# A change to a kernel

A Trainium2 kernel in raw Bass for eight cores. Each change is traced through the code before it is run; then its result is given, and at the end why.

## The inputs

From the reference program:

~~~python
D_MODEL = 1024
BATCH = 2
SEQ = 8192
DEPTH = 2
N_MIXERS = 2
CONV_WIDTH = 31
POOL_WINDOWS = (2, 4, 8, 16)
N_POOL_GROUPS = len(POOL_WINDOWS)
POOL_GROUP_DIM = D_MODEL // N_POOL_GROUPS
D_FF = ((8 * D_MODEL // 3 + 255) // 256) * 256
N_ADA = 6
EPS = 1e-6
N_CONV_LAYERS = (DEPTH + 1) // 2
N_POOL_LAYERS = DEPTH // 2
def setup_inputs(seed: int = 0) -> dict:
    key = jax.random.key(seed)
    ks = iter(jax.random.split(key, 32))
    D, F = D_MODEL, D_FF
    nrm = lambda shape, s: jax.random.normal(next(ks), shape, jnp.float32) * s
    return {
        "x": nrm((BATCH, SEQ, D), 1.0),
        "c": nrm((BATCH, D), 1.0),
        "ada_w": nrm((DEPTH, D, N_ADA * D), 0.5 * D ** -0.5),
        "ada_b": nrm((DEPTH, N_ADA * D), 0.01),
        "norm_mix_g": 1.0 + nrm((DEPTH, D), 0.02),
        "norm_ffn_g": 1.0 + nrm((DEPTH, D), 0.02),
        "conv_w1": nrm((N_CONV_LAYERS, D, 2 * D), D ** -0.5),
        "conv_b1": nrm((N_CONV_LAYERS, 2 * D), 0.01),
        "conv_wdw": nrm((N_CONV_LAYERS, CONV_WIDTH, D), CONV_WIDTH ** -0.5),
        "conv_bdw": nrm((N_CONV_LAYERS, D), 0.01),
        "conv_ln_g": 1.0 + nrm((N_CONV_LAYERS, D), 0.02),
        "conv_ln_b": nrm((N_CONV_LAYERS, D), 0.01),
        "conv_w2": nrm((N_CONV_LAYERS, D, D), D ** -0.5),
        "conv_b2": nrm((N_CONV_LAYERS, D), 0.01),
        "pool_w": nrm((N_POOL_LAYERS, N_POOL_GROUPS, POOL_GROUP_DIM, POOL_GROUP_DIM), POOL_GROUP_DIM ** -0.5),
        "pool_ls": 1.0 + nrm((N_POOL_LAYERS, D), 0.02),
        "ffn_w_gate": nrm((DEPTH, D, F), D ** -0.5),
        "ffn_w_up": nrm((DEPTH, D, F), D ** -0.5),
        "ffn_w_down": nrm((DEPTH, F, D), F ** -0.5),
        "final_g": 1.0 + nrm((D,), 0.02),
    }
~~~

## The kernel

This version passes the check below. Parts that the changes do not touch are left out, as marked.

~~~python
import numpy as np
import contextlib
import concourse.bass as bass
import concourse.mybir as mybir
from concourse.bass_utils import run_bass_kernel_spmd
F32 = mybir.dt.float32
BF16 = mybir.dt.bfloat16
U8 = mybir.dt.uint8
AF = mybir.ActivationFunctionType
ALU = mybir.AluOpType
DSIZE = {F32: 4, BF16: 2, U8: 1}
D = 1024
NCH = 8
# ... lines 14 to 16 left out
TOK = 2048
PH = 8
HB = 6
NB = HB + TOK // PH
NT = NB * PH
TB0 = [0, 54, 106, 158, 210]
TNB = [54, 52, 52, 52, 52]
NTL = len(TB0)
TILES = list(range(NTL))
SKIP = {"a1": 0, "a3": 4, "f0": 4, "pm": 4, "f1": 6, "fin": 6}
NG = 8
# ... lines 28 to 34 left out
ADA_BLK = 512
N_ADA_BLK = 6 * D // ADA_BLK
POOL_W = (2, 4, 8, 16)
QB = [12, 13, 13, 13, 13]
# ... lines 39 to 46 left out
class Ev:
    def __init__(self, sem, keys, step=1):
        self.sem = sem
        self.at = {k: step * (i + 1) for i, k in enumerate(keys)}
def blocks(k, j):
    lo = SKIP[k] if j == 0 else 0
    return TB0[j] + lo, TNB[j] - lo
def ncols(k, j):
    return PH * blocks(k, j)[1]
def spread(groups, steps):
    out, s = [], 0
    for g in range(groups):
        k = -(-(steps - s) // (groups - g))
# ... lines 60 to 66 stand in the diff
    for n, (t, lo, hi) in enumerate([(base, 0, 1)] + list(tracks)):
        w = [(PE_LEN if n == 0 else CHAIN_LEN).get(s[0], 0) for s in t]
        total, at = max(1, sum(w)), 0
        for s, v in zip(t, w):
            out.append((lo + (hi - lo) * (at + (v / 2 if n == 0 else 0)) / total, n, s))
            at += v
    return [s for _, _, s in sorted(out, key=lambda v: v[:2])]
def sq(k, j):
    return [("sq", k, j, c) for c in range(NCH)]
def norm(k, j):
    return [("st", k, j), ("rt", k, j), ("rc", k, j)] + [("sc", k, j, c) for c in range(NCH)]
# ... lines 78 to 84 left out
def ffn_unit(unit, before, k=None):
    dn = [("dn",) + before + (do,) for do in range(NCH)] if before else []
    dn = with_squares(dn, k, before[2]) if k else dn
    if not unit:
        return dn
    out = []
    for fi, share in enumerate(spread(PIECES[unit[1]][1], len(dn))):
# ... lines 92 to 109 stand in the diff
    after = {i: [] for i in range(len(base))}
    for c, at in enumerate(((1, 2), (3, 4), (5, 6), (8, 9), (10, 11), (13, 14), (18, 19))):
        for g in range(NG):
            after[at[g // 4]].append(("conv", c, g))
    for c, at in ((2, 3), (3, 5), (4, 7), (5, 10), (6, 12), (7, 15)):
        for q in range(4):
            after[at + q // 2].append(("cm", c, q))
# ... lines 117 to 132 stand in the diff
        if 2 <= k < NTL + 2:
            out += norm("f0", k - 2)[:2]
            tracks.append((norm("f0", k - 2)[2:], 0, 0.45))
        if k < NTL:
# ... lines 137 to 144 stand in the diff
            tracks.append(([("wt", 0, 2)], 0, 1))
        pw2 = with_squares([("pw2", k - 1, do) for do in range(NCH)], "f0", k - 1) if 1 <= k <= NTL else []
        u = ffn_unit(units[k - 3], units[k - 4] if k >= 4 else None) if k >= 3 else []
        base = weave(u, (pw2, 0.1, 1)) if u else pw2
        out += weave(base, *tracks) if base else [s for t in tracks for s in t[0]]
    before = units[-1]
# ... lines 151 to 164 left out
    for u, unit in enumerate(units):
        k = "pm" if before[:2] == (0, NP - 1) else None
        steps = ffn_unit(unit, before, k)
# ... lines 168 to 171 left out
        if 0 <= u - 3 < NTL:
            qs = [("q", u - 3, i, h) for i in range(-1 if u == 3 else 0, 4) for h in range(2)]
            mix = with_squares([("mix", u - 3, co) for co in range(NCH)], "f1", u - 3)
# ... lines 175 to 182 left out
        before = unit
# ... lines 184 to 199 left out
def build_nc():
    nc = bass.Bass("TRN2", target_bir_lowering=False)
    x_d = nc.dram_tensor("x", [128, NCH, NT], F32, kind="ExternalInput").ap()
    pv_d = nc.dram_tensor("pv", [128, NPV], F32, kind="ExternalInput").ap()
    adaw_d = nc.dram_tensor("adaw", [2, N_ADA_BLK, 128, NCH * ADA_BLK], F32, kind="ExternalInput").ap()
    w1_d = nc.dram_tensor("w1", [4, 128, NCH * 512], F32, kind="ExternalInput").ap()
    wv_d = nc.dram_tensor("wv", [128, NCH * TAP * PH], F32, kind="ExternalInput").ap()
    w2_d = nc.dram_tensor("w2", [128, NCH * D], F32, kind="ExternalInput").ap()
# ... lines 208 to 213 left out
    with contextlib.ExitStack() as st:
        SB_BYTES = 212480
        sb = st.enter_context(nc.sbuf_tensor("sb", [128, SB_BYTES], U8))
        ps = st.enter_context(nc.psum_tensor("ps", [128, 4096], F32))
        cur = [0]
        def carve(nbytes):
            a = cur[0]
            cur[0] = a + (nbytes + 63) // 64 * 64
            assert cur[0] <= SB_BYTES, ("SBUF overflow", cur[0])
            return a
        def view(off, shape, dt):
            n = int(np.prod(shape)) * DSIZE[dt]
            a = sb[:, off:off + n].bitcast(dt)
            if len(shape) == 2:
                a = a.rearrange("p (a b) -> p a b", a=shape[0])
            elif len(shape) == 3:
                a = a.rearrange("p (a b c) -> p a b c", a=shape[0], b=shape[1])
            return a
# ... lines 232 to 243 stand in the diff
        RS = [view(carve(NMAX * 4), [NMAX], F32) for _ in range(2)]
        TB = [view(carve(NMAX * 4), [NMAX], F32) for _ in range(2)]
        SG = [view(carve(NMAX * 4), [NMAX], F32) for _ in range(2)]
        SLOT = 3 * NCH * NF * 128 * 2
# ... lines 248 to 258 stand in the diff
        CM = [view(CM_off + i * TAP * 256, [TAP, 16, PH], BF16) for i in range(2)]
        UP_off = CM_off + 2 * TAP * 256
        UP = [view(UP_off + i * NG * NB * 2, [NG, NB], BF16) for i in range(3)]
        SQ1 = view(UP_off + NG * NB * 2, [NCH, NMAX], BF16)
        assert UP_off + 3 * NG * NB * 2 <= R_off + 2 * SLOT + 320
        slot_off = [HA_off, R_off + SLOT, R_off]
        ring = []
        for b in slot_off:
            ring.append((view(b, [NCH, NF * 128], BF16),
                         view(b + NCH * NF * 128 * 2, [NCH, NF * 128], BF16),
                         view(b + 2 * NCH * NF * 128 * 2, [NF, D], BF16)))
        P_off = slot_off[1]
        PW = view(P_off, [4, 2, 256], BF16)
        BAND = view(P_off + 4096, [4, BANDC], BF16)
        Q = [view(P_off + 4096 + 3520 + i * D * 2, [D], BF16) for i in range(5)]
        SQP = view(P_off + 4096 + 3520 + 5 * D * 2, [NCH, 416], BF16)
# ... lines 275 to 280 stand in the diff
        WV = view(Z_off, [NCH * TAP, PH], BF16)
        PSB = [ps[:, b * 512:(b + 1) * 512] for b in range(8)]
        def pv(name, i=0, n=1):
            return PVS[:, PV[name] + i: PV[name] + i + n]
        def mod_vec(L, v):
            return MOD[:, L, v * 8:(v + 1) * 8]
        def xv(k, j, c):
            t = X[:, c, PH * TB0[j]:PH * (TB0[j] + TNB[j])].rearrange("p (s b) -> p s b", s=PH)
            return t[:, :, TNB[j] - blocks(k, j)[1]:]
        def uv(k, j, c):
            b0, nb = blocks(k, j)
            return UV[:, c, :, b0:b0 + nb]
        ALL = order()
        def of(*kinds):
            return [s for s in ALL if s[0] in kinds]
        PAIR = of("pw1", "g")
# ... lines 297 to 307 stand in the diff
        for s in of("g"):
            if s[1:4] not in UNITS:
                UNITS.append(s[1:4])
        UNIT_I = {u: i for i, u in enumerate(UNITS)}
        RING = [(L, p) for L in (0, 1) for p in range(NP)]
        def sem(name):
            return st.enter_context(nc.semaphore(name))
        d_pv = sem("d_pv")
        d_x = [sem("d_x%d" % j) for j in TILES]
        d_ada4 = [sem("d_ada4_%d" % i) for i in range(4)]
        d_ada = sem("d_ada")
        d_wv = sem("d_wv")
        d_w1 = [sem("d_w1_%d" % i) for i in range(4)]
        d_w2 = [sem("d_w2_%d" % i) for i in range(2)]
        d_pw = sem("d_pw")
        d_up = [sem("d_up%d" % i) for i in range(3)]
        d_v = [sem("d_v%d" % i) for i in range(3)]
# ... lines 325 to 330 stand in the diff
        pe_u = Ev(sem("pe_u"), of("u"))
        pe_out = Ev(sem("pe_out"), OUT)
        pe_q = Ev(sem("pe_q"), of("q"))
        act_csil = Ev(sem("act_csil"), [0])
        act_sq = Ev(sem("act_sq"), of("sq"))
        act_mean = Ev(sem("act_mean"), TILES)
        act_rt = Ev(sem("act_rt"), of("rt"))
        act_tb = Ev(sem("act_tb"), TBS)
        act_sg = Ev(sem("act_sg"), PAIR)
        act_v = Ev(sem("act_v"), of("conv"))
        act_xb = Ev(sem("act_xb"), of("xb"))
# ... lines 342 to 347 stand in the diff
        dve_cen = Ev(sem("dve_cen"), of("ln"))
        dve_tb = Ev(sem("dve_tb"), TBS)
        dve_u = Ev(sem("dve_u"), of("pw1"))
        dve_mask = Ev(sem("dve_mask"), of("mask"))
        dve_cm = Ev(sem("dve_cm"), of("cm"))
        dve_x = Ev(sem("dve_x"), of("pw2", "dn", "mix"))
        dve_z = Ev(sem("dve_z"), of("u"))
        dve_y = Ev(sem("dve_y"), of("y"))
# ... lines 356 to 359 left out
        def sq_buf(k):
            return {"a1": SQ1, "a3": SQA, "pm": SQP}.get(k, SQF)
        def rs_buf(k):
# ... lines 363 to 368 stand in the diff
        def out_bank(s):
            return PSB[6 + OUT_I[s] % 2]
        def part(j, i):
# ... lines 372 to 383 left out
        with nc.Block() as block:
            @block.sync
            def _(e):
                def up_load(c):
                    e.wait_ge(dve_u.sem, dve_u.at["pw1", c, NTL - 1])
                    e.wait_ge(dve_mask.sem, dve_mask.at["mask", c])
                    if c == 0:
                        e.wait_ge(pe_stat.sem, pe_stat.at["st", "a1", NTL - 1])
                    if c >= 3:
                        e.wait_ge(d_v[c % 3], 16 * NG * (c // 3))
                    for g in range(NG):
                        e.dma_start(out=UP[c % 3][:, g, :],
                                    in_=UV[16 * g:16 * (g + 1), c].rearrange("p s b -> p (s b)")).then_inc(d_up[c % 3], 16)
                def v_store(c):
                    for g in range(NG):
                        e.wait_ge(act_v.sem, act_v.at["conv", c, g])
                        if g == 0:
                            e.wait_ge(d_up[c % 3], 16 * NG * (c // 3 + 1))
                        e.dma_start(out=UV[16 * g:16 * (g + 1), c, :, 4:NB], in_=UP[c % 3][:, g, 4:NB]).then_inc(d_v[c % 3], 16)
# ... lines 403 to 409 stand in the diff
                    e.dma_start(out=X[:, :, a:b], in_=x_d[:, :, a:b]).then_inc(d_x[j], 16)
                up_load(0)
                for c in range(1, NCH):
                    up_load(c)
                    v_store(c - 1)
                v_store(NCH - 1)
# ... lines 416 to 429 stand in the diff
                    L, b = divmod(i, N_ADA_BLK)
                    src = adaw_d[L, b].rearrange("p (k c) -> p k c", k=NCH)
# ... lines 432 to 446 stand in the diff
                    e.dma_start(out=W2[:, a * h:a * (h + 1), :],
                                in_=w2_d[:, a * h * D:a * (h + 1) * D].rearrange("p (k c) -> p k c", k=a)).then_inc(d_w2[h], 16)
                def weights(L, p):
# ... lines 450 to 453 left out
                    if r == 0:
                        e.wait_ge(pe_pw1.sem, pe_pw1.at["pw1", NCH - 1, NTL - 1])
                    elif r == 1:
                        for c in range(NCH - 3, NCH):
                            e.wait_ge(d_v[c % 3], 16 * NG * (c // 3 + 1))
                        e.wait_ge(pe_out.sem, pe_out.at["conv", NCH - 1, NG - 1])
                    elif r == 2:
                        e.wait_ge(pe_out.sem, pe_out.at["pw2", NTL - 1, NCH - 1])
                        e.wait_ge(pe_stat.sem, pe_stat.at["st", "a3", NTL - 1])
                    elif r == 7:
                        e.wait_ge(pe_out.sem, pe_out.at["mix", NTL - 1, NCH - 1])
                        e.wait_ge(pe_stat.sem, pe_stat.at["st", "pm", NTL - 1])
                    else:
                        e.wait_ge(pe_out.sem, pe_out.at[("dn",) + RING[r - 3] + (NTL - 1, NCH - 1)])
                    off = NCH * 128 * f0
                    e.dma_start(out=g[:, :, :nf * 128],
                                in_=wg_d[L, :, off:off + NCH * nf * 128].rearrange("p (k c) -> p k c", k=NCH)).then_inc(d_rg[0][s], 16)
                    e.dma_start(out=u[:, :, :nf * 128],
# ... lines 472 to 490 stand in the diff
                    elif s[0] == "w2":
                        w2(s[1])
                    elif s[0] == "wt":
                        weights(s[1], s[2])
                    elif s[0] == "pool":
                        e.wait_ge(pe_out.sem, pe_out.at["dn", 0, NP - 2, NTL - 1, NCH - 1])
# ... lines 497 to 499 left out
            def _(e):
# ... lines 501 to 516 left out
                def one_free(s):
                    i = ONE_I[s]
                    if i:
# ... lines 520 to 525 stand in the diff
                            e.wait_ge(dve_var.sem, dve_var.at[t[2], 1])
                def zero_free(s):
                    i = ZERO_I[s]
                    if i:
# ... lines 530 to 534 left out
                        else:
                            e.wait_ge(act_rt.sem, act_rt.at[("rt",) + t[1:]])
                def mods(s):
                    i = s[1]
                    if i < 4:
                        e.wait_ge(d_ada4[i], 16)
                        w = ADA4[i]
# ... lines 542 to 558 stand in the diff
                        for c in range(NCH):
                            e.wait_ge(act_sq.sem, act_sq.at["sq", k, j, c])
                            e.matmul(cols(PSB[0], n), ONESD, uv(k, j, c), start=c == 0, stop=c == NCH - 1)
                    bank = PSB[1] if k == "a3" else PSB[0]
                    for c in range(NCH):
                        e.wait_ge(act_sq.sem, act_sq.at["sq", k, j, c])
                        m = e.matmul(bank[:, :n], ONESD, sq_buf(k)[:, c, :n], start=c == 0, stop=c == NCH - 1)
                    m.then_inc(pe_stat.sem, 1)
                def pw1(s):
# ... lines 568 to 574 stand in the diff
                    pair_free(s)
# ... lines 576 to 582 stand in the diff
                        m = e.matmul(pg[:, :n], w[:, kc, 256 + jj * 128:256 + (jj + 1) * 128], HA[:, kc, a:a + n],
                                     start=kc == 0, stop=kc == NCH - 1)
                    m.then_inc(pe_pw1.sem, 1)
                def conv(s):
# ... lines 587 to 596 left out
                def pw2(s):
# ... lines 598 to 603 left out
                    for kc in range(NCH):
                        if do == 0:
                            e.wait_ge(act_tb.sem, act_tb.at["ln", j, kc])
# ... lines 607 to 609 left out
                def gate(s):
# ... lines 611 to 616 left out
                    for kc in range(NCH):
                        if p == 0 and fi == 0:
                            e.wait_ge(act_tb.sem, act_tb.at["sc", k, j, kc])
# ... lines 620 to 646 left out
                def q(s):
# ... lines 648 to 655 left out
                    for g in (2 * h, 2 * h + 1):
                        for kc in range(2):
                            if i <= 0:
                                e.wait_ge(act_tb.sem, act_tb.at["sc", "pm", j, 2 * g + kc])
# ... lines 660 to 662 left out
                def mix(s):
# ... lines 664 to 679 left out
                                     band_past(j, i, g).rearrange("p (s b) -> p s b", s=PH), start=False, stop=True)
                    m.then_inc(pe_out.sem, 1)
# ... lines 682 to 687 stand in the diff
                        pw1(s)
                    elif s[0] == "conv":
                        conv(s)
                    elif s[0] == "pw2":
                        pw2(s)
# ... lines 693 to 703 left out
            def _(e):
                def square(s):
                    _, k, j, c = s
                    n = ncols(k, j)
                    if c == 0:
# ... lines 709 to 712 left out
                        if k == "a1":
                            e.wait_ge(d_x[j], 16)
                        if k == "a3" and j == 0:
                            e.wait_ge(pe_out.sem, pe_out.at["conv", NCH - 1, NG - 1])
                        if k == "f0" and j == 0:
                            e.wait_ge(pe_pw1.sem, pe_pw1.at["pw1", NCH - 1, NTL - 1])
                        if k == "pm" and j == 0:
                            e.wait_ge(pe_out.sem, pe_out.at["dn", 0, NP - 2, NTL - 1, NCH - 1])
                    if k == "a3":
                        e.wait_ge(d_v[c % 3], 16 * NG * (c // 3 + 1))
                    if k == "f0":
                        e.wait_ge(dve_x.sem, dve_x.at["pw2", j, c])
                    if k == "pm":
                        e.wait_ge(dve_x.sem, dve_x.at["dn", 0, NP - 1, j, c])
                    if k == "f1":
                        e.wait_ge(dve_x.sem, dve_x.at["mix", j, c])
                    if k == "fin":
                        e.wait_ge(dve_x.sem, dve_x.at["dn", 1, NP - 1, j, c])
                    src = uv(k, j, c) if k == "a3" else xv(k, j, c)
                    e.activation(cols(sq_buf(k)[:, c], n), src, AF.Square).then_inc(act_sq.sem, 1)
                def root(s):
                    _, k, j = s
                    n = ncols(k, j)
                    rs = rs_buf(k)
                    same = [t for t in of("rt") if rs_buf(t[1]) is rs]
                    i = same.index(s)
                    e.wait_ge(pe_stat.sem, pe_stat.at["st", k, j])
                    if i:
# ... lines 741 to 746 stand in the diff
                        e.copy(MEAN[:, :n], PSB[0][:, :n]).then_inc(act_mean.sem, 1)
                        e.wait_ge(dve_var.sem, dve_var.at[j, 1])
                        e.activation(rs[:, :n], rs[:, :n], AF.Sqrt, bias=EPSB[:, 0:1]).then_inc(act_rt.sem, 1)
                    else:
                        e.activation(rs[:, :n], PSB[0][:, :n], AF.Sqrt, bias=EPSB[:, 0:1]).then_inc(act_rt.sem, 1)
                def normed(s):
# ... lines 753 to 765 stand in the diff
                        a = 0
                        if j == 0:
                            a = PH * 2
                            e.activation(cols(HM[:, c], a), src[:, :, 0:2], AF.Identity, bias=sh[:, c:c + 1],
                                         scale=gm[:, c:c + 1])
                            src = src[:, :, 2:]
                        src = src.rearrange("p s (i b) -> p s i b", i=4)
                        dst = HM[:, c, a:a + 4 * PH * QB[j]].rearrange("p (i s b) -> p s i b", i=4, s=PH)
                    e.activation(dst, src, AF.Identity, bias=sh[:, c:c + 1], scale=gm[:, c:c + 1]).then_inc(act_tb.sem, 1)
                def ln(s):
                    _, j, c = s
                    n = ncols("a3", j)
                    e.wait_ge(dve_tb.sem, dve_tb.at[s])
                    e.activation(uv("a3", j, c), cols(TB[TBS_I[s] % 2], n), AF.Silu, bias=pv("lnb", c),
                                 scale=pv("lng", c)).then_inc(act_tb.sem, 1)
# ... lines 781 to 789 left out
                def sigmoid(s):
                    _, oc, j = s
# ... lines 792 to 798 stand in the diff
                    e.wait_ge(pe_g.sem, pe_g.at[s])
                    e.activation(sg[:, :n], pair_banks(s)[0][:, :n], AF.Silu).then_inc(act_sg.sem, 1)
                def conv(s):
                    _, c, g = s
                    n = NB - 4
                    e.wait_ge(pe_out.sem, pe_out.at[s])
                    e.activation(UP[c % 3][:, g, 4:NB], out_bank(s)[:, :n], AF.Identity,
                                 bias=pv("bdw", c * NG + g)).then_inc(act_v.sem, 1)
                def x_bias(s):
# ... lines 808 to 814 stand in the diff
                    _, rows, buf = part(j, i)
                    e.wait_ge(pe_q.sem, pe_q.at[s])
                    if j:
                        e.wait_ge(pe_out.sem, pe_out.at["mix", j - 1, NCH - 1])
                    e.copy(buf[:rows, h * 512:(h + 1) * 512], PSB[1 - h][:rows, :]).then_inc(act_q.sem, 1)
                e.wait_ge(d_pv, 16)
                e.activation(CSIL, pv("c", 0, 8), AF.Silu).then_inc(act_csil.sem, 1)
                e.wait_ge(dve_const.sem, 3)
                for s in ALL:
                    if s[0] == "sq":
# ... lines 825 to 833 stand in the diff
                            e.wait_ge(dve_der.sem, dve_der.at[1, "gf"])
                        normed(s)
                    elif s[0] == "ln":
                        ln(s)
                    elif s[0] == "pw1":
# ... lines 839 to 848 left out
            def _(e):
                def mod(s):
                    L, b = divmod(s[1], N_ADA_BLK)
                    e.wait_ge(pe_mod.sem, pe_mod.at[s])
                    e.tensor_tensor(MOD[:, L, 4 * b:4 * b + 4], PSB[1][:, 0:4], pv("adab", L * 48 + 4 * b, 4),
# ... lines 854 to 862 stand in the diff
                        e.tensor_scalar(DER[:, L, 1, :], mod_vec(L, 2), 1.0, None, ALU.add).then_inc(dve_der.sem, 1)
                        e.wait_ge(dve_der.sem, dve_der.at[L, "gm"])
                        e.tensor_tensor(DER[:, L, 2, :], DER[:, L, 1, :], pv("b2" if L == 0 else "pls", 0, 8),
                                        ALU.mult).then_inc(dve_der.sem, 1)
                    elif which == "ffn":
                        e.scalar_tensor_tensor(DER[:, L, 3, :], mod_vec(L, 4), 1.0, pv("nfg", L * 8, 8), ALU.add,
# ... lines 869 to 874 stand in the diff
                    rs = rs_buf(k)
                    if k == "a3":
                        e.wait_ge(act_mean.sem, act_mean.at[j])
                        e.tensor_tensor(rs[:, :n], MEAN[:, :n], MEAN[:, :n], ALU.mult).then_inc(dve_var.sem, 1)
                        e.wait_ge(dve_var.sem, dve_var.at[j, 0])
                        e.tensor_tensor(rs[:, :n], PSB[1][:, :n], rs[:, :n], ALU.subtract).then_inc(dve_var.sem, 1)
                    e.wait_ge(act_rt.sem, act_rt.at[s])
                    e.reciprocal(rs[:, :n // 2], rs[:, :n // 2])
                def recip_rest(s):
# ... lines 884 to 886 left out
                    e.reciprocal(rs[:, n // 2:n], rs[:, n // 2:n]).then_inc(dve_rs.sem, 1)
                def tb_free(s):
                    i = TBS_I[s]
                    if i >= 2:
                        e.wait_ge(act_tb.sem, act_tb.at[TBS[i - 2]])
                    return TB[i % 2]
                def scaled(s):
                    _, k, j, c = s
                    n = ncols(k, j)
                    if c == 0:
# ... lines 897 to 902 stand in the diff
                    if c == 0:
                        e.wait_ge(dve_rs.sem, dve_rs.at["rc", "a3", j])
                    tb = tb_free(s)
                    e.tensor_tensor(cols(tb, n), uv("a3", j, c), cols(MEAN, n), ALU.subtract).then_inc(dve_cen.sem, 1)
                    e.wait_ge(dve_cen.sem, dve_cen.at[s])
                    e.tensor_tensor(tb[:, :n], tb[:, :n], rs_buf("a3")[:, :n], ALU.mult).then_inc(dve_tb.sem, 1)
                def glu(s):
# ... lines 910 to 916 stand in the diff
                    e.wait_ge(dve_u.sem, dve_u.at["pw1", c, 0])
                    e.tensor_scalar(UV[:, c, :, 0:HB], UV[:, c, :, 0:HB], pv("mask"), None, ALU.mult).then_inc(dve_mask.sem, 1)
                def conv_matrices(s):
# ... lines 920 to 923 left out
                    if c >= 2:
                        e.wait_ge(pe_out.sem, pe_out.at["conv", c - 2, NG - 1])
                    w = WV[:, c * TAP + q * n:c * TAP + (q + 1) * n, :]
                    e.tensor_tensor(CM[c % 2][:, q * n:(q + 1) * n],
                                    w.rearrange("p a (o r) -> p a o r", o=1).to_broadcast([128, n, 16, PH]),
                                    EQ.rearrange("p (o c r) -> p o c r", o=1, r=1).to_broadcast([128, n, 16, PH]),
                                    ALU.mult).then_inc(dve_cm.sem, 1)
                def product(s):
# ... lines 932 to 938 left out
                    e.wait_ge(act_sg.sem, act_sg.at[g])
                    e.tensor_tensor(z[:, fi, :n], pair_banks(s)[1][:, :n], SG[PAIR_I[g] % 2][:, :n],
                                    ALU.mult).then_inc(dve_z.sem, 1)
                def update(s, k, j, c, gate):
                    n = ncols(k, j)
                    e.wait_ge(pe_out.sem, pe_out.at[s])
                    e.scalar_tensor_tensor(xv(k, j, c), cols(out_bank(s), n), gate, xv(k, j, c), ALU.mult,
                                           ALU.add).then_inc(dve_x.sem, 1)
                def final(s):
                    _, j, c = s
                    n = ncols("fin", j)
                    if c == 0:
                        e.wait_ge(dve_rs.sem, dve_rs.at["rc", "fin", j])
                    e.wait_ge(act_sq.sem, act_sq.at["sq", "fin", j, c])
                    e.scalar_tensor_tensor(xv("fin", j, c), xv("fin", j, c), pv("fing", c), cols(RS[0], n), ALU.mult,
                                           ALU.mult).then_inc(dve_y.sem, 1)
                e.memset(ONESD, 1.0 / D).then_inc(dve_const.sem, 1)
                e.memset(EPSB, EPS).then_inc(dve_const.sem, 1)
                e.wait_ge(d_pv, 16)
                e.tensor_copy(EQ, pv("eq", 0, 16)).then_inc(dve_const.sem, 1)
                e.wait_ge(act_csil.sem, 1)
                e.tensor_copy(CACT, CSIL).then_inc(dve_const.sem, 1)
# ... lines 961 to 966 stand in the diff
                        recip(s)
# ... lines 968 to 974 stand in the diff
                        glu(s)
                    elif s[0] == "mask":
# ... lines 977 to 979 left out
                    elif s[0] == "pw2":
                        if s[2] == 0:
                            e.wait_ge(dve_der.sem, dve_der.at[0, "gm"])
# ... lines 983 to 986 left out
                    elif s[0] == "dn":
                        _, L, p, j, do = s
                        if j == 0 and do == 0 and p == 0:
                            e.wait_ge(dve_der.sem, dve_der.at[L, "gf"])
                        update(s, "f%d" % L, j, do, DER[:, L, 4, do:do + 1])
                    elif s[0] == "mix":
                        if s[2] == 0:
                            e.wait_ge(dve_der.sem, dve_der.at[1, "gm2"])
# ... lines 995 to 998 left out
def _chunked(v):
    v = np.asarray(v, np.float32)
    lead = v.shape[:-1]
    n = v.shape[-1] // 128
    return np.moveaxis(v.reshape(lead + (n, 128)), -1, 0)
# ... lines 1004 to 1019 left out
def prepare_inputs(x, c, ada_w, ada_b, norm_mix_g, norm_ffn_g, conv_w1, conv_b1, conv_wdw, conv_bdw,
# ... lines 1021 to 1024 left out
    B, S, _ = x.shape
# ... lines 1026 to 1029 left out
    w1 = np.asarray(conv_w1[0], f)
# ... lines 1031 to 1052 left out
        return np.concatenate(parts, axis=1)
# ... lines 1054 to 1071 left out
    for core in range(n_cores):
# ... lines 1073 to 1084 left out
        def put(name, arr):
            arr = np.asarray(arr, f).reshape(128, -1)
            pvv[:, PV[name]:PV[name] + arr.shape[1]] = arr
        put("c", _chunked(np.asarray(c, f)[b]))
# ... lines 1089 to 1095 stand in the diff
        put("b2", _chunked(np.asarray(conv_b2[0], f)))
        put("pls", _chunked(np.asarray(pool_ls[0], f)))
        put("fing", _chunked(np.asarray(final_g, f)))
        put("eq", eq)
        pvv[:, PV["mask"]] = 0.0 if k == 0 else 1.0
        in_maps.append({"x": xl, "pv": pvv, "adaw": adaw, "w1": w1l, "wv": wv, "w2": w2l, "wg": wgl, "wu": wul,
# ... lines 1102 to 1113 left out
    for core, r in enumerate(results):
# ... lines 1115 to 1119 left out
def kernel(**inputs):
    x = inputs["x"]
    B, S, _ = x.shape
# ... lines 1123 to 1127 left out
~~~

## The check

Each version is built for the chip and then run in the instruction-level simulator with its race detector on. The run must end, and the outputs must be finite and agree with the reference within bounds. A version can fail by a data race, a semaphore race, a deadlock, NaN or inf, wrong values, a read of memory that it has not written, or a refusal by the build. The simulator fills memory that was never written with NaN and refuses most reads of bytes that still belong to an earlier tile.

## Change 1, to the kernel above

~~~diff
--- before.py
+++ after.py
@@ -60,7 +60,7 @@
         out.append(list(range(s, s + k)))
         s += k
     return out
-PE_LEN = {"mods": 5, "st": 8, "pw1": 16, "conv": 3, "pw2": 8, "g": 8, "u": 8, "dn": 4, "q": 3, "mix": 5}
+PE_LEN = {"mods": 5, "bw": 5, "st": 8, "pw1": 16, "conv": 3, "pw2": 8, "g": 8, "u": 8, "dn": 4, "q": 3, "mix": 5}
 CHAIN_LEN = {"st": 0, "rt": 32, "rc": 8, "sc": 5, "ln": 7, "q": 9, "mix": 8, "sq": 3, "xb": 3, "y": 4, "mods": 6}
 def weave(base, *tracks):
     out = []
@@ -92,18 +92,19 @@
         out += [("g",) + unit + (fi,), ("u",) + unit + (fi,)] + [dn[i] for i in share]
     return out
 def first_order():
-    out = [("mods", 0)] + sq("a1", 0) + [("mods", 1), ("st", "a1", 0), ("rt", "a1", 0), ("rc", "a1", 0), ("mods", 2), ("mods", 3),
-                                         ("der", 0, "mix")] + [("sc", "a1", 0, c) for c in range(NCH)]
+    out = sq("a1", 0) + [("st", "a1", 0), ("rt", "a1", 0), ("rc", "a1", 0), ("mods", 2), ("mods", 3), ("der", 0, "mix")]
+    out += [("sc", "a1", 0, c) for c in range(NCH)]
     for j in TILES:
         steps = [("pw1", oc, j) for oc in range(4)]
         for oc in range(4 if j == 0 else 0):
             steps.insert(2 * oc + 1, ("mask", oc))
-        if j + 1 < NTL:
+        if j == 0:
+            nxt = sq("a1", 1) + norm("a1", 1)
+            steps = [("mods", 0), ("mods", 1), ("der", 0, "sh"), ("bw", 0)] + steps[:4] + [("bw", 1)] + steps[4:]
+            out += steps[:8] + nxt[:9] + steps[8:11] + nxt[9:11] + steps[11:] + nxt[11:]
+        elif j + 1 < NTL:
             nxt = sq("a1", j + 1) + norm("a1", j + 1)
-            if j == 0:
-                out += steps[:4] + nxt[:9] + steps[4:6] + nxt[9:11] + steps[6:] + nxt[11:]
-            else:
-                out += nxt[:8] + steps[:1] + nxt[8:11] + steps[1:2] + nxt[11:14] + steps[2:3] + nxt[14:17] + steps[3:] + nxt[17:]
+            out += nxt[:8] + steps[:1] + nxt[8:11] + steps[1:2] + nxt[11:14] + steps[2:3] + nxt[14:17] + steps[3:] + nxt[17:]
         else:
             out += steps
     base = [(oc, j) for oc in range(4, NCH) for j in TILES]
@@ -117,16 +118,16 @@
     for i in range(4, 9):
         after[1 + 4 * (i - 4)] += [("mods", i), ("ada", i + 1)]
     after[5].append(("der", 0, "gm"))
-    after[11].append(("w2", 0))
     for i, t in enumerate([("xb", j, c) for j in TILES for c in range(NCH)]):
         after[8 + i // 4].append(t)
     out += [("cm", c, q) for c in range(2) for q in range(4)]
     for i, (oc, j) in enumerate(base):
+        out += [("bw", oc // 2)] if j == 0 and oc % 2 == 0 else []
         out += [("pw1", oc, j)] + ([("mask", oc)] if j == 0 else []) + after[i]
     return out + [("conv", NCH - 1, g) for g in range(NG)]
 def order():
     out = first_order()
-    out += sq("a3", 0) + [("mods", 9), ("der", 0, "ffn"), ("w2", 1), ("wt", 0, 0), ("ada", 10)]
+    out += sq("a3", 0) + [("mods", 9), ("der", 0, "ffn"), ("ada", 10), ("w2", 1), ("wt", 0, 0)]
     units = [(0, 0, j) for j in TILES]
     for k in range(NTL + 3):
         tracks = []
@@ -137,8 +138,9 @@
             tracks.append((lnorm(k), 0.3 if k > 1 else 0, 0.95))
         if k + 1 < NTL:
             tracks.append((sq("a3", k + 1), 0.6, 1))
-        if k in (1, 2):
-            out += [("mods", 9 + k), ("ada", 10 + k)] + ([("der", 0, "gf")] if k == 2 else [])
+        if k in (2, 4):
+            n = 9 + k // 2
+            out += [("mods", n), ("ada", n + 1)] + ([("der", 0, "gf")] if k == 4 else [])
         if k == 4:
             tracks.append(([("wt", 0, 1)], 0, 1))
         if k == NTL + 1:
@@ -232,12 +234,15 @@
         def cols(buf, n):
             return buf[:, :n].rearrange("p (s b) -> p s b", s=PH)
         X = view(carve(NCH * NT * 4), [NCH, NT], F32)
-        UV = view(carve(NCH * NT * 2), [NCH, PH, NB], BF16)
+        UV_off = carve(NCH * NT * 2)
+        UV = view(UV_off, [NCH, PH, NB], BF16)
         PVS = view(carve(NPV * 4), [NPV], F32)
         MOD = view(carve(2 * 48 * 4), [2, 48], F32)
         DER = view(carve(2 * 6 * 8 * 4), [2, 6, 8], F32)
         CACT = view(carve(8 * 2), [8], BF16)
         CSIL = view(carve(8 * 4), [8], F32)
+        SHB = view(carve(8 * 2), [8], BF16)
+        B1E = view(carve(16 * 4), [16], F32)
         EQ = view(carve(16 * 2), [16], BF16)
         ONESD = view(carve(128 * 2), [128], BF16)
         EPSB = view(carve(4), [1], F32)
@@ -248,11 +253,11 @@
         SQ_BYTES = NCH * 416 * 2
         HA_off = carve(NCH * NT * 2)
         HA = view(HA_off, [NCH, NT], BF16)
-        ADA4 = [view(HA_off + i * NCH * ADA_BLK * 2, [NCH, ADA_BLK], BF16) for i in range(4)]
         SQF = view(HA_off + SLOT, [NCH, 416], BF16)
         MEAN = view(HA_off + SLOT + SQ_BYTES, [416], F32)
         R_off = carve(2 * SLOT + 320)
-        W1 = [view(R_off + i * NCH * 512 * 2, [NCH, 512], BF16) for i in range(2)]
+        W1_off = [R_off, R_off + NCH * 512 * 2, UV_off + 6 * NT * 2, R_off + NCH * 512 * 2]
+        W1 = [view(o, [NCH, 512], BF16) for o in W1_off]
         W2 = view(R_off, [NCH, D], BF16)
         SQA = view(R_off + NCH * D * 2, [NCH, 416], BF16)
         CM_off = R_off + NCH * D * 2
@@ -275,6 +280,7 @@
         assert 4 * BANDC * 2 <= 3520 and 4096 + 3520 + 5 * D * 2 + SQ_BYTES <= SLOT
         ADA_off = carve(NCH * ADA_BLK * 2)
         ADA = view(ADA_off, [NCH, ADA_BLK], BF16)
+        ADA4 = [view(o, [NCH, ADA_BLK], BF16) for o in (UV_off + 4 * NT * 2, ADA_off, HA_off, HA_off + NCH * ADA_BLK * 2)]
         HM = view(ADA_off, [NCH, 416], BF16)
         Z_off = carve(2 * NF * 416 * 2)
         Z = [view(Z_off + i * NF * 416 * 2, [NF, 416], BF16) for i in range(2)]
@@ -297,11 +303,11 @@
         PAIR_I = {s: i for i, s in enumerate(PAIR)}
         OUT = of("conv", "pw2", "dn", "mix")
         OUT_I = {s: i for i, s in enumerate(OUT)}
-        ONE = [s for s in ALL if s[0] == "mods" or s[:2] == ("st", "a3") or s[0] == "q" and s[3] == 0]
+        ONE = [s for s in ALL if s[0] in ("mods", "bw") or s[:2] == ("st", "a3") or s[0] == "q" and s[3] == 0]
         ONE_I = {s: i for i, s in enumerate(ONE)}
         ZERO = [s for s in ALL if s[0] == "st" or s[0] == "q" and s[3] == 1]
         ZERO_I = {s: i for i, s in enumerate(ZERO)}
-        TBS = of("sc", "ln")
+        TBS = [s for s in of("sc", "ln") if s[1] != "a1"]
         TBS_I = {s: i for i, s in enumerate(TBS)}
         STS = of("st")
         UNITS = []
@@ -325,6 +331,7 @@
         d_rg = [[sem("d_r%s%d" % (k, i)) for i in range(3)] for k in "gud"]
         d_y = sem("d_y")
         pe_mod = Ev(sem("pe_mod"), of("mods"))
+        pe_bw = Ev(sem("pe_bw"), of("bw"))
         pe_stat = Ev(sem("pe_stat"), STS)
         pe_pw1 = Ev(sem("pe_pw1"), of("pw1"))
         pe_g = Ev(sem("pe_g"), of("g"))
@@ -342,6 +349,8 @@
         act_q = Ev(sem("act_q"), of("q"))
         dve_const = Ev(sem("dve_const"), range(4))
         dve_mod = Ev(sem("dve_mod"), of("mods"))
+        dve_b1 = Ev(sem("dve_b1"), of("bw"))
+        dve_h = Ev(sem("dve_h"), [s for s in of("sc") if s[1] == "a1"])
         dve_der = Ev(sem("dve_der"), [(L, w) for _, L, k in of("der") for w in ((k, "gm2") if k == "gm" else (k,))])
         dve_var = Ev(sem("dve_var"), [(j, i) for j in TILES for i in range(2)])
         dve_rs = Ev(sem("dve_rs"), of("rc"))
@@ -363,6 +372,8 @@
             return RS[1] if k in ("a3", "pm") else RS[0]
         def last_use(k, j):
             return {"a3": ("ln", j, NCH - 1), "fin": ("y", j, NCH - 1)}.get(k, ("sc", k, j, NCH - 1))
+        def b1_col(oc, gate):
+            return B1E[:, 4 * (oc // 2) + 2 * gate + oc % 2:][:, :1]
         def pair_banks(s):
             i = PAIR_I[("g",) + s[1:] if s[0] == "u" else s] % 2
             return PSB[2 + 2 * i], PSB[3 + 2 * i]
@@ -403,7 +414,7 @@
                 e.dma_start(out=PVS, in_=pv_d).then_inc(d_pv, 16)
                 for j in TILES:
                     if j == 1:
-                        e.wait_ge(d_ada4[3], 16)
+                        e.wait_ge(d_ada4[1], 16)
                     if j in (2, 3):
                         e.wait_ge(d_w1[j - 2], 16)
                     a, b = PH * TB0[j], PH * (TB0[j] + TNB[j])
@@ -416,14 +427,15 @@
                 for j in TILES:
                     b0, nb = blocks("fin", j)
                     a = PH * (b0 - HB)
-                    e.wait_ge(dve_y.sem, dve_y.at["y", j, NCH - 1])
-                    if j == 0:
+                    if j in (0, NTL - 1):
                         for c in range(NCH):
+                            e.wait_ge(dve_y.sem, dve_y.at["y", j, c])
                             e.dma_start(out=y_d[:, c, a:a + PH * nb].rearrange("p (s b) -> p s b", s=PH),
                                         in_=xv("fin", j, c)).then_inc(d_y, 16)
                     else:
+                        e.wait_ge(dve_y.sem, dve_y.at["y", j, NCH - 1])
                         e.dma_start(out=y_d[:, :, a:a + PH * nb], in_=X[:, :, PH * b0:PH * (b0 + nb)]).then_inc(d_y, 16)
-                e.wait_ge(d_y, 16 * (NTL - 1 + NCH))
+                e.wait_ge(d_y, 16 * (NTL - 2 + 2 * NCH))
             @block.gpsimd
             def _(e):
                 def ada(i):
@@ -432,15 +444,17 @@
                     if i < 4:
                         e.dma_start(out=ADA4[i], in_=src).then_inc(d_ada4[i], 16)
                         return
-                    if i > 4:
+                    if i == 4:
+                        e.wait_ge(pe_mod.sem, pe_mod.at["mods", 1])
+                    else:
                         e.wait_ge(pe_mod.sem, pe_mod.at["mods", i - 1])
                     e.dma_start(out=ADA, in_=src).then_inc(d_ada, 16)
                 def w1(b):
-                    if b >= 2:
-                        e.wait_ge(pe_pw1.sem, pe_pw1.at["pw1", 2 * b - 3, NTL - 1])
-                    e.dma_start(out=W1[b % 2], in_=w1_d[b].rearrange("p (k c) -> p k c", k=NCH)).then_inc(d_w1[b], 16)
+                    if b == 3:
+                        e.wait_ge(pe_pw1.sem, pe_pw1.at["pw1", 3, NTL - 1])
+                    e.dma_start(out=W1[b], in_=w1_d[b].rearrange("p (k c) -> p k c", k=NCH)).then_inc(d_w1[b], 16)
                 def w2(h):
-                    e.wait_ge(pe_pw1.sem, pe_pw1.at["pw1", 5 + 2 * h, NTL - 1])
+                    e.wait_ge(pe_pw1.sem, pe_pw1.at["pw1", 7 if h else 1, NTL - 1])
                     if h == 1:
                         e.wait_ge(d_v[(NCH - 1) % 3], 16 * NG * ((NCH - 1) // 3 + 1))
                     a = NCH // 2
@@ -472,19 +486,20 @@
                                 in_=wu_d[L, :, off:off + NCH * nf * 128].rearrange("p (k c) -> p k c", k=NCH)).then_inc(d_rg[1][s], 16)
                     e.dma_start(out=d[:, :nf, :],
                                 in_=wd_d[L, :, f0 * D:(f0 + nf) * D].rearrange("p (f c) -> p f c", f=nf)).then_inc(d_rg[2][s], 16)
+                ada(2)
+                ada(3)
+                e.wait_ge(d_x[0], 16)
+                w1(0)
                 ada(0)
                 ada(1)
-                e.wait_ge(d_x[0], 16)
-                ada(2)
-                ada(3)
-                w1(0)
                 e.wait_ge(d_x[1], 16)
                 w1(1)
                 e.wait_ge(d_x[NTL - 1], 16)
                 e.dma_start(out=WV, in_=wv_d.rearrange("p (a r) -> p a r", r=PH)).then_inc(d_wv, 16)
+                w1(2)
                 ada(4)
-                w1(2)
                 w1(3)
+                w2(0)
                 for s in ALL:
                     if s[0] == "ada":
                         ada(s[1])
@@ -520,6 +535,8 @@
                         t = ONE[i - 1]
                         if t[0] == "mods":
                             e.wait_ge(dve_mod.sem, dve_mod.at[t])
+                        elif t[0] == "bw":
+                            e.wait_ge(dve_b1.sem, dve_b1.at[t])
                         elif t[0] == "q":
                             e.wait_ge(act_q.sem, act_q.at[t])
                         else:
@@ -542,17 +559,27 @@
                     else:
                         e.wait_ge(d_ada, 16 * (i - 3))
                         w = ADA
-                    if i == 0:
-                        e.wait_ge(dve_const.sem, 4)
                     one_free(s)
                     for jj in range(4):
                         for kc in range(NCH):
                             m = e.matmul(PSB[1][:, jj:jj + 1], w[:, kc, jj * 128:(jj + 1) * 128],
                                          CACT[:, kc:kc + 1], start=kc == 0, stop=kc == NCH - 1)
                     m.then_inc(pe_mod.sem, 1)
+                def shift_bias(s):
+                    b = s[1]
+                    e.wait_ge(d_w1[b], 16)
+                    e.wait_ge(dve_der.sem, dve_der.at[0, "sh"])
+                    one_free(s)
+                    for jj in range(4):
+                        for kc in range(NCH):
+                            m = e.matmul(PSB[1][:, jj:jj + 1], W1[b][:, kc, jj * 128:(jj + 1) * 128], SHB[:, kc:kc + 1],
+                                         start=kc == 0, stop=kc == NCH - 1)
+                    m.then_inc(pe_bw.sem, 1)
                 def stat(s):
                     _, k, j = s
                     n = ncols(k, j)
+                    if (k, j) == ("a1", 0):
+                        e.wait_ge(dve_const.sem, 4)
                     zero_free(s)
                     if k == "a3":
                         one_free(s)
@@ -568,7 +595,7 @@
                     _, oc, j = s
                     n = ncols("a1", j)
                     a = PH * TB0[j]
-                    w = W1[oc // 2 % 2]
+                    w = W1[oc // 2]
                     jj = oc % 2
                     if j == 0:
                         e.wait_ge(d_w1[oc // 2], 16)
@@ -576,7 +603,7 @@
                     pa, pg = pair_banks(s)
                     for kc in range(NCH):
                         if oc == 0:
-                            e.wait_ge(act_tb.sem, act_tb.at["sc", "a1", j, kc])
+                            e.wait_ge(dve_h.sem, dve_h.at["sc", "a1", j, kc])
                         e.matmul(pa[:, :n], w[:, kc, jj * 128:(jj + 1) * 128], HA[:, kc, a:a + n],
                                  start=kc == 0, stop=kc == NCH - 1)
                     for kc in range(NCH):
@@ -682,6 +709,8 @@
                 for s in ALL:
                     if s[0] == "mods":
                         mods(s)
+                    elif s[0] == "bw":
+                        shift_bias(s)
                     elif s[0] == "st":
                         stat(s)
                     elif s[0] == "pw1":
@@ -741,6 +770,8 @@
                         t = last_use(*same[i - 1][1:])
                         if t[0] == "y":
                             e.wait_ge(dve_y.sem, dve_y.at[t])
+                        elif t[1] == "a1":
+                            e.wait_ge(dve_h.sem, dve_h.at[t])
                         else:
                             e.wait_ge(dve_tb.sem, dve_tb.at[t])
                     if k == "a3":
@@ -753,13 +784,12 @@
                     _, k, j, c = s
                     n = ncols(k, j)
                     L = 1 if k in ("pm", "f1") else 0
-                    mix = k in ("a1", "pm")
+                    mix = k == "pm"
                     gm = DER[:, L, 0 if mix else 3, :]
                     sh = mod_vec(L, 0 if mix else 3)
                     e.wait_ge(dve_tb.sem, dve_tb.at[s])
-                    a = PH * TB0[j]
                     src = cols(TB[TBS_I[s] % 2], n)
-                    dst = cols(HA[:, c, a:a + n], n) if k == "a1" else uv(k, j, c)
+                    dst = uv(k, j, c)
                     if k == "pm":
                         if c == 0 and j:
                             e.wait_ge(pe_q.sem, pe_q.at["q", j - 1, 3, 1])
@@ -792,7 +822,9 @@
                     n = ncols("a1", j)
                     sg = sg_free(s)
                     e.wait_ge(pe_pw1.sem, pe_pw1.at[s])
-                    e.activation(sg[:, :n], pair_banks(s)[1][:, :n], AF.Sigmoid, bias=pv("b1", 8 + oc)).then_inc(act_sg.sem, 1)
+                    if j == 0 and oc % 2 == 0:
+                        e.wait_ge(dve_b1.sem, dve_b1.at["bw", oc // 2])
+                    e.activation(sg[:, :n], pair_banks(s)[1][:, :n], AF.Sigmoid, bias=b1_col(oc, 1)).then_inc(act_sg.sem, 1)
                 def gate(s):
                     n = ncols("f%d" % s[1], s[3])
                     sg = sg_free(s)
@@ -808,7 +840,7 @@
                     _, j, c = s
                     if (j, c) == (0, 0):
                         e.wait_ge(dve_der.sem, dve_der.at[0, "gm2"])
-                    e.wait_ge(dve_tb.sem, dve_tb.at["sc", "a1", j, c])
+                    e.wait_ge(dve_h.sem, dve_h.at["sc", "a1", j, c])
                     e.activation(xv("f0", j, c), xv("f0", j, c), AF.Identity, bias=DER[:, 0, 2, c:c + 1]).then_inc(act_xb.sem, 1)
                 def q(s):
                     _, j, i, h = s
@@ -825,9 +857,7 @@
                         square(s)
                     elif s[0] == "rt":
                         root(s)
-                    elif s[0] == "sc":
-                        if s == ("sc", "a1", 0, 0):
-                            e.wait_ge(dve_der.sem, dve_der.at[0, "mix"])
+                    elif s[0] == "sc" and s in TBS_I:
                         if s == ("sc", "f0", 0, 0):
                             e.wait_ge(dve_der.sem, dve_der.at[0, "ffn"])
                         if s == ("sc", "pm", 0, 0):
@@ -854,9 +884,11 @@
                                     ALU.add).then_inc(dve_mod.sem, 1)
                 def derive(s):
                     _, L, which = s
-                    b = {"mix": 3, "gm": 5, "ffn": 9, "gf": 11}[which]
+                    b = {"sh": 1, "mix": 3, "gm": 5, "ffn": 9, "gf": 11}[which]
                     e.wait_ge(dve_mod.sem, dve_mod.at["mods", L * N_ADA_BLK + b])
-                    if which == "mix":
+                    if which == "sh":
+                        e.tensor_copy(SHB, mod_vec(0, 0)).then_inc(dve_der.sem, 1)
+                    elif which == "mix":
                         e.scalar_tensor_tensor(DER[:, L, 0, :], mod_vec(L, 1), 1.0, pv("nmg", L * 8, 8), ALU.add,
                                                ALU.mult).then_inc(dve_der.sem, 1)
                     elif which == "gm":
@@ -869,6 +901,10 @@
                                                ALU.mult).then_inc(dve_der.sem, 1)
                     else:
                         e.tensor_scalar(DER[:, L, 4, :], mod_vec(L, 5), 1.0, None, ALU.add).then_inc(dve_der.sem, 1)
+                def bias(s):
+                    b = s[1]
+                    e.wait_ge(pe_bw.sem, pe_bw.at[s])
+                    e.tensor_tensor(B1E[:, 4 * b:4 * b + 4], PSB[1][:, 0:4], pv("b1", 4 * b, 4), ALU.add).then_inc(dve_b1.sem, 1)
                 def recip(s):
                     _, k, j = s
                     n = ncols(k, j)
@@ -897,6 +933,16 @@
                         e.wait_ge(dve_rs.sem, dve_rs.at["rc", k, j])
                     tb = tb_free(s)
                     e.tensor_tensor(cols(tb, n), xv(k, j, c), cols(rs_buf(k), n), ALU.mult).then_inc(dve_tb.sem, 1)
+                def modulated(s):
+                    _, k, j, c = s
+                    n = ncols(k, j)
+                    a = PH * TB0[j]
+                    if c == 0:
+                        e.wait_ge(dve_rs.sem, dve_rs.at["rc", k, j])
+                        if j == 0:
+                            e.wait_ge(dve_der.sem, dve_der.at[0, "mix"])
+                    e.scalar_tensor_tensor(cols(HA[:, c, a:a + n], n), xv(k, j, c), DER[:, 0, 0, c:c + 1], cols(rs_buf(k), n),
+                                           ALU.mult, ALU.mult).then_inc(dve_h.sem, 1)
                 def ln(s):
                     _, j, c = s
                     n = ncols("a3", j)
@@ -910,7 +956,7 @@
                     _, oc, j = s
                     n = ncols("a1", j)
                     e.wait_ge(act_sg.sem, act_sg.at[s])
-                    e.scalar_tensor_tensor(uv("a1", j, oc), cols(pair_banks(s)[0], n), pv("b1", oc),
+                    e.scalar_tensor_tensor(uv("a1", j, oc), cols(pair_banks(s)[0], n), b1_col(oc, 0),
                                            cols(SG[PAIR_I[s] % 2], n), ALU.add, ALU.mult).then_inc(dve_u.sem, 1)
                 def mask(s):
                     c = s[1]
@@ -961,6 +1007,8 @@
                 for s in ALL:
                     if s[0] == "mods":
                         mod(s)
+                    elif s[0] == "bw":
+                        bias(s)
                     elif s[0] == "der":
                         derive(s)
                     elif s[0] == "rt":
@@ -968,7 +1016,7 @@
                     elif s[0] == "rc":
                         recip_rest(s)
                     elif s[0] == "sc":
-                        scaled(s)
+                        scaled(s) if s in TBS_I else modulated(s)
                     elif s[0] == "ln":
                         ln(s)
                     elif s[0] == "pw1":
@@ -1089,7 +1137,8 @@
         put("adab", _chunked(np.asarray(ada_b, f)))
         put("nmg", _chunked(np.asarray(norm_mix_g, f)))
         put("nfg", _chunked(np.asarray(norm_ffn_g, f)))
-        put("b1", _chunked(np.asarray(conv_b1[0], f)))
+        b1 = _chunked(np.asarray(conv_b1[0], f)).reshape(128, 2, NCH // 2, 2)
+        put("b1", b1.transpose(0, 2, 1, 3))
         put("bdw", bdw)
         put("lng", _chunked(np.asarray(conv_ln_g[0], f)))
         put("lnb", _chunked(np.asarray(conv_ln_b[0], f)))
~~~

### Trace

1. Hunks in order.
- `PE_LEN` gains "bw". `first_order` puts squares and stat of tile 0 first, then mods 2, 3 and der mix, then mods 0, 1, der sh and bw 0.
- `("w2", 0)` leaves `after[11]`. bw 2 and bw 3 precede the first pw1 of oc 4 and oc 6. ada 10 moves before w2 1. mods 10 and 11 move to k = 2 and 4.
- New SBUF: SHB and B1E. `W1` becomes four views, with W1[2] inside UV. ADA4 sits in UV, ADA and HA.
- ONE gains bw; TBS loses a1. New semaphores: pe_bw, dve_b1, dve_h.
- Sync waits d_ada4[1], and the y store is split for tiles 0 and 4. gpsimd loads are reordered.
- PE gets `shift_bias`. ACT loses the a1 scaling. DVE gets `modulated`, `bias` and der "sh". The host permutes b1.

2. Space. Are 128 more bytes available? X 67072, UV 33536. The listed `put` names and mask give 273 columns, so PVS is about 1152. MOD and DER take 768; the six 64-byte items 384; ONESD 256. RS, TB and SG at NMAX 432 take 10368. HA is 33536. With NF = 4, SLOT = 24576 and R = 49472. ADA 8192, Z 6656. The sum is 211392 against 212480, leaving about 1088. NMAX, NF and NPV are defined on unseen lines, but these values agree with the printed asserts and views. It fits.

3. ADA4[0] in UV. One UV chunk is 2096·2 = 4192 bytes. `UV_off + 4 * NT * 2` plus 8192 stays inside chunks 4 and 5 (8384). Who writes chunk 4 first? `glu` for oc 4, j 0. It waits act_sg, which waits pe_pw1 of (4,0), issued on PE after mods 0. Matmuls finish in program order, as the Trainium skill's TensorE page states, so the weights have been read by then.

4. W1[2] at chunks 6 and 7: `w1(2)` has no wait, and nothing has written those bytes before. Its readers are bw 2 and pw1 of oc 4 and 5. The first overwrite is glu of (6,0), whose pe_pw1 value comes after (5,4), because `base` runs oc outer and j inner. The UP loads of chunks 6 and 7 wait on dve_u of their own chunk. v_store(6) comes later still.

5. W1[1] and W1[3] share bytes. `w1(3)` waits for pw1 (3,4), the last reader; bw 1 is earlier on PE. W2's first half is 4·1024·2 = 8192 bytes at R_off, exactly W1[0]. `w2(0)` waits `at["pw1", 1, 4]`, and oc 0 at j 4 and bw 0 precede that. The second half waits oc 7. CM starts at R_off + 16384, so no conv buffer meets the early w2(0).

6. ADA4[1] is ADA. `if i == 4: wait pe_mod.at["mods", 1]`. Does the count still mean that? ALL has mods in order 2, 3, 0, 1, 4, so at = 1, 2, 3, 4, 5, and the wait is for 4. Later loads wait for mods i-1, monotone. ADA4[2] and [3] occupy the first 16384 bytes of HA. `modulated` first waits `dve_der.at[0, "mix"]`, which derive increments after dve_mod 2 (mods 3), which follows pe_mod 2. Both readers are finished.

7. Load cycle. gpsimd: ada 2, ada 3, wait d_x[0], w1 0, ada 0, ada 1, wait d_x[1]. Sync: x 0 unguarded, x 1 after d_ada4[1], x 2 after d_w1[0], x 3 after d_w1[1]. w1(1) needs only x 1. The last x frees WV, w1(2) and ada(4). ada(4) needs PE mods 1, which precedes everything that wants w1(3). w1(3) needs pw1 (3,4), and no mods 4 stands before it in ALL. Then w2(0) is already satisfied, and ada(5) needs mods 4, whose load is out. No cycle here.

8. Tile 0 by hand. `steps` has 13 entries: mods 0, mods 1, der sh, bw 0, pw1 0, mask 0, pw1 1, mask 1, bw 1, pw1 2, mask 2, pw1 3, mask 3. The emission is [:8], nxt[:9] (eight squares and st), [8:11], rt and rc, [11:], eight sc. rt of tile 1 on ACT waits dve_h of (0,7), which DVE performs earlier. PE pw1 (0,0) waits dve_h chunk by chunk. ACT sigmoid (0,0) waits dve_b1 of bw 0; DVE runs bias before glu. All four engines follow ALL, and each wait points backwards in it.

9. PSB[1]. Chain in ONE: mods 2, 3, 0, 1, bw 0, bw 1, bw 2, mods 4, 5, 6, bw 3, mods 7. `one_free` waits dve_mod or dve_b1 of the predecessor, through the added `elif t[0] == "bw"`. So no matmul shares the bank with a DVE read. Each column's own `start` clears bits, not data, and nothing accumulates across columns afterwards.

10. Could mods 10 or 11 stand between an a3 stat and its root, so that one_free waits for a DVE step behind it? At k = 2 they are appended to `out` before lnorm(k) is woven, after iteration k-1 is fully emitted. Only f0's st and rt come before, and those use bank 0. At k = 4 der gf stands before the weave that contains the first dn (`units[k - 4]`, k = 4). That update also waits dve_der "gf". ada 12 waits mods 11, whose weights were requested at k = 2. Closed.

11. Constants. The removed `dve_const` wait of 4 moves to stat a1 0, the first PE step, so CACT and ONESD are ready for mods 2. ACT waits only 3 after incrementing csil, so DVE's fourth is reachable.

12. Bias indices. W1 columns are a(2b), a(2b+1), gate, gate. b1 as (128, gate, oc//2, oc%2) transposed gives 4b + 2·gate + oc%2, equal to `b1_col`. For oc 5, gate 1: 8+2+1 = 11. Mathematically W·(x·rs·g + sh) splits into HA plus the bias. SHB is written from MOD 0..7 after dve_mod 4, so both blocks are in. B1E reaches glu through dve_b1, ACT and act_sg; odd oc follow in ACT order.

13. `modulated` takes X, a [P,1] scalar and RS, all SBUF from partition 0, out bf16: legal, with no differing quadrants. X is ordered through sq, st, rt. `x_bias` now waits dve_h before rewriting X. Renamed keys: pw1, root and x_bias no longer ask act_tb or dve_tb for a1; tb_free indexes the shorter TBS consistently. Left-out lines could hold another such key, and that is not guessed at.

14. Output. Tiles 0 and 4 give 8 stores each, the other three one each: 19 = 5 - 2 + 16. For tile 4, xv skips nothing, so [8, 52] matches y's (s b) order. Each channel waits its own dve_y.

15. Weighing. No fault was found in the printed lines. The riskiest new access is W1[2] under UV chunks 6 and 7, closed by `e.wait_ge(act_sg.sem, act_sg.at[s])` in glu behind pw1 (6,0). The remaining doubt lies in unseen lines. The forecast is a pass.

Verdict before the run: it passes the check (chance of passing: 88 in 100).

### Result

The version passed the check. It also gave the right result on a Trainium2 chip.

## Why change 1 passed

A near version failed with a data race:

~~~text
RaceCondition: Single-core race (core 0)
WRITE(sb) without proper synchronization with prior op WRITE(sb) that updates d_ada4_0 to 16, but this WRITE only waited on d_ada4_0 >= 0. The prior op is SDMA packets on SWDGE queue 0 (qPoolDynamic) engines 0,1,2,3,4,5,6,7,8,9,10,11,12,13,14,15 (#3 on engine 0).
Prior Instruction I-322 :  PL DMACopy out=[dt.bfloat16@sb_set+56768:[[106240, 128], [1, 4096]]] in=[dt.float32@adaw_set:[[4096, 128], [1, 4096]]] queue=qPoolDynamic mode=Copy oob_is_err=True cce_op=AluOpType.bypass single_packet=False ant_dge_precooked=False  update:S[d_ada4_0]+=16
[cut]
~~~

From that version to this one:

~~~diff
--- before.py
+++ after.py
@@ -254,5 +254,4 @@
         HA_off = carve(NCH * NT * 2)
         HA = view(HA_off, [NCH, NT], BF16)
-        ADA4 = [view(HA_off + i * NCH * ADA_BLK * 2, [NCH, ADA_BLK], BF16) for i in range(4)]
         SQF = view(HA_off + SLOT, [NCH, 416], BF16)
         MEAN = view(HA_off + SLOT + SQ_BYTES, [416], F32)
@@ -282,4 +281,5 @@
         ADA_off = carve(NCH * ADA_BLK * 2)
         ADA = view(ADA_off, [NCH, ADA_BLK], BF16)
+        ADA4 = [view(o, [NCH, ADA_BLK], BF16) for o in (UV_off + 4 * NT * 2, ADA_off, HA_off, HA_off + NCH * ADA_BLK * 2)]
         HM = view(ADA_off, [NCH, 416], BF16)
         Z_off = carve(2 * NF * 416 * 2)
@@ -445,5 +445,7 @@
                         e.dma_start(out=ADA4[i], in_=src).then_inc(d_ada4[i], 16)
                         return
-                    if i > 4:
+                    if i == 4:
+                        e.wait_ge(pe_mod.sem, pe_mod.at["mods", 1])
+                    else:
                         e.wait_ge(pe_mod.sem, pe_mod.at["mods", i - 1])
                     e.dma_start(out=ADA, in_=src).then_inc(d_ada, 16)
~~~

The place most easily broken is the start of HA. In the new order mods 2 and 3 come first, so `derive`'s wait on `("mods", 3)` for "mix" is a count of 2, and `modulated` writes tile 0 into HA before mods 0 and 1. In the old kernel the same ADA4 line was safe: mods ran 0 to 3, so that wait was a count of 4 and covered all four blocks.

The near version kept all four in HA. Its I-322 updates d_ada4_0 and writes at element 56768, byte 113536, which step 2's sizes give as HA_off. Block 0 fills HA bytes 0 to 8191, under h chunks 0 and 1. The later write waited only for `d_ada4_0 >= 0`; its instruction is cut, likely `modulated`'s.

Here only blocks 2 and 3 lie in HA, and "mix" covers both. Block 0 is in UV, whose first writer there is `glu` behind pw1 (4,0). Block 1 is in ADA, so ada(4) needs `e.wait_ge(pe_mod.sem, pe_mod.at["mods", 1])`, a count of 4.

The deciding rule, that a write to bytes that a pending DMA writes must be ordered after its completion, comes from the message. The skill's DMA page gives the full semaphore count as that completion.

The trace in hindsight. Steps 3 and 6 decided it: step 3 ties block 0 in UV to mods 0 before `glu` of oc 4, step 6 ties blocks 2 and 3 in HA to "mix" and block 1 to the count of 4. The near message also supports step 2: its address 113536 equals the sum down to HA. Step 15 named W1[2] as the riskiest access; the failure on record lay in ADA4's bytes, which steps 3 and 6 had closed. Steps 2, 10 and 13 rested partly on left-out lines (constants, `lnorm`, other keys); the pass settles those doubts for the check.

To carry over. When a reorder lets an output start after only some of several prefetched blocks are consumed, recount what its wait now covers, and check that every block under that output is among them; when a block moves to another buffer, check that buffer's next load too.
